# A change to a kernel

A Trainium2 kernel in Tile. Each change is traced through the code before it is run; then its result is given, and at the end why.

## The inputs

From the reference program:

~~~python
D_MODEL = 1024
BATCH = 1
SEQ = 256
DEPTH = 1
HEAD_DIM = 64
ATTN_HEADS = 8
ATTN_WIDTH = ATTN_HEADS * HEAD_DIM
ROPE_DIM = HEAD_DIM // 4
ROPE_THETA = 500000.0
DILATED_PATTERNS = ((128, 1), (512, 4), (2048, 16))
HG_HEADS = 4
HG_EXPAND = 128
HG_VDIM = 128
HG_KDIM = HG_HEADS * HG_EXPAND
HG_WIDTH = HG_HEADS * HG_VDIM
HG_CHUNK = 64
MIX_WIDTH = ATTN_WIDTH + HG_WIDTH
IN_SIZES = (ATTN_WIDTH, ATTN_WIDTH, ATTN_WIDTH, HG_KDIM, HG_KDIM, HG_WIDTH, HG_WIDTH)
IN_COLS = sum(IN_SIZES)
D_FF = 2816
EPS = 1e-6
NEG_INF = -1e30
DEPTH_2 = 2
CHUNK = 64
D_A = D_MODEL // 2
S5_H = 16
S5_G = D_A // S5_H
S5_P = 64
DT_MIN = 1e-3
DT_MAX = 1e-1
D_B = D_MODEL - D_A
POOL_WINDOWS = (2, 4, 8, 16)
POOL_GROUPS = len(POOL_WINDOWS)
POOL_C = D_B // POOL_GROUPS
SB_HEADS = 16
SB_HEAD_DIM = D_MODEL // SB_HEADS
SB_BLOCK = 128
N_EXPERTS = 16
N_EXPERT_GROUPS = 4
EXPERTS_PER_GROUP = N_EXPERTS // N_EXPERT_GROUPS
TOP_K = 2
D_EXPERT = 512
PLE_DIM = 256
LN_EPS = 1e-5
F32 = jnp.float32
def setup_inputs(seed=0):
    out = dict(first_inputs(seed))
    for name, value in second_inputs(seed + 1).items():
        if name != "x":
            out[name + "_2"] = value
    return out
def setup_inputs(seed=0):
    import zlib
    import numpy as np
    out = dict(_drawn_inputs(seed))
    spreads = {}
    factors = {'q_norm': 3.985,
     'k_norm': 4.227,
     's5_lambda_re_2': 64.0,
     's5_b_re_2': 3.438,
     'ffn2_norm': 3.438,
     's5_b_im_2': 6.584,
     's5_c_re_2': 2.778,
     's5_c_im_2': 3.234,
     'ln_ffn_g_2': 2.814,
     'ln_ffn_b_2': 2.954}
    for name, (base, spread) in spreads.items():
        noise = np.random.default_rng([zlib.crc32(name.encode()), seed]).standard_normal(out[name].shape)
        drawn = base * np.exp(spread * noise) if base else spread * noise
        out[name] = jnp.asarray(drawn.astype(out[name].dtype))
    for name, factor in factors.items():
        out[name] = (out[name] * factor).astype(out[name].dtype)
    return out
~~~

## The kernel

This version passes the check below. Parts that the changes do not touch are left out, as marked.

~~~python
from contextlib import ExitStack
import concourse.bass as bass
import concourse.tile as tile
from concourse import mybir
from concourse._compat import with_exitstack
F32 = mybir.dt.float32
F32R = mybir.dt.float32r
BF = mybir.dt.bfloat16
I32 = mybir.dt.int32
AF = mybir.ActivationFunctionType
OP = mybir.AluOpType
AX = mybir.AxisListType
P = 128
D = 1024
T = 256
DFF = 2816
NE = 16
DE = 512
CAP = 64
ALPHA = 4.0 ** 0.25
NEG = -1e30
C_ROPE, C_POOL, C_IOTA = 0, 32, 96
O_UNEG, O_LT, O_HG, O_LOW, O_CNT = 0, 128, 256, 384, 400
NCST, NONCE = 160, 784
V_HGO, V_PSC, V_LB0, V_LB1, V_D, V_LRE, V_LIM, V_LDT = 0, 1, 5, 9, 13, 17, 33, 49
V_G = 65
NVEC = 153
G_FFN1, G_MIX, G_FFN2 = 8, 9, 10
RING, RING3, H3 = 11, 13, 6
SPLIT = 832
PLE = (0, 0, 0, 2, 5, 8)
S5 = ("U0 U0 O0 U1 O0 O1 U1 O1 O2 V0 O2 V0 W0 W1 O3 V1 O3 V1 W2 W3 Y0 Y0 Y1 Y1 p0 p1 Y2 Y2 P4 Y3 Y3 G0 G1 "
      "P5 G2 G3 p2 p3 P6 L0 L1 L2 L3 P7 P0 P1")
MIX = ("q0 q0 q0 q0 q0 q1 q1 q1 q1 q1 A0 A1 A0 v0 A0 A1 v0 v0 v0 h0 A1 A0 h0 A0 h0 A1 A1 h0 f0 f0 A2 f0 "
       "f0 A2 d0 i0 A3 A2 A3 i0 A2 A2 A3 A3 A3 i0 i0 r0 g0 r0 r0 r0 g0 r0 g0 r0 g0 r0 P0 g0 P1 g0 P2 P3 "
       "P4 P5")
STICK = ("V0 V0 V0 V0 Q0 Q0 Q0 Q0 A0 Q1 Q1 A0 A1 Q1 A0 Q1 A1 A0 A1 A2 Q2 Q2 A1 A2 Q2 A3 A3 A2 Q2 A3 A2 A3 "
         "A4 V1 A5 V1 A4 V1 A4 V1 A5 A4 Q3 Q3 A5 Q3 Q3 A6 A5 P0 A7 P1 A6 P2 A6 P3 A7 A6 P4 A7 A7 P5")
@with_exitstack
def transformer_kernel(ctx: ExitStack, tc: tile.TileContext, A, out, stop=None):
    nc = tc.nc
    PE, V, S, G = nc.tensor, nc.vector, nc.scalar, nc.gpsimd
    cpool = ctx.enter_context(tc.tile_pool(name="cst", bufs=1))
    hpool = ctx.enter_context(tc.tile_pool(name="h", bufs=8))
    rpool = ctx.enter_context(tc.tile_pool(name="r", bufs=RING))
    xpool = ctx.enter_context(tc.tile_pool(name="x", bufs=4))
    qpool = ctx.enter_context(tc.tile_pool(name="q", bufs=9))
    mpool = ctx.enter_context(tc.tile_pool(name="m", bufs=1))
    spool = ctx.enter_context(tc.tile_pool(name="s", bufs=7))
    psum = ctx.enter_context(tc.tile_pool(name="ps", bufs=4, space=bass.MemoryType.PSUM))
    pacc = ctx.enter_context(tc.tile_pool(name="pa", bufs=4, space=bass.MemoryType.PSUM))
    def tl(pool, tag, cols, shape, dt, name, bufs=None):
        n = 1
        for s in shape:
            n *= s
        assert n <= cols, (name, shape)
        t = pool.tile([P, cols], dt, tag=tag, name=name, bufs=bufs)
        t = t[:, :n]
        if len(shape) == 2:
            t = t.rearrange("p (a b) -> p a b", b=shape[1])
        elif len(shape) == 3:
            t = t.rearrange("p (a b c) -> p a b c", b=shape[1], c=shape[2])
        elif len(shape) == 4:
            t = t.rearrange("p (a b c d) -> p a b c d", b=shape[1], c=shape[2], d=shape[3])
        return t
    cur = {}
    def H(shape, dt=F32, name="h"):
        return tl(hpool, "h", 1024, shape, dt, name)
    def M(shape, dt=F32, name="m", wide=None):
        if wide is None and cur["both"]:
            cur["m_n"] = (cur.get("m_n", -1) + 1) % (H3 + RING3)
            wide = cur["m_n"] >= H3
        if wide:
            return tl(mpool, "r3", 1024, shape, dt, name, RING3)
        return tl(mpool, "m", 1024, shape, dt, name, H3)
    cur["both"] = True
    def X(shape, dt=F32, name="x"):
        return tl(xpool, "x", 1024, shape, dt, name)
    def XH(shape, dt=F32, name="xh"):
        return tl(xpool, "xh", 1024, shape, dt, name)
    def Q(shape, dt=F32, name="q"):
        return tl(qpool, "q", 512, shape, dt, name)
    def SM(shape, dt=F32, name="s"):
        return tl(spool, "s", 64, shape, dt, name)
    def PT(shape, name="pt"):
        return tl(psum, "t", 512, shape, F32, name)
    def PA(shape, name="pa"):
        return tl(pacc, "a", 512, shape, F32, name)
    LEAD_FIRST = [G,V,V,G]
    LEAD_MIX, LEAD_FFN, LEAD_S5, LEAD_STICK = [G, V, V, V], [G, V, V, V], [G, G, G, G], [G,G]
    LEND = [X, XH] * 4 + [H] * 4
    def fb(ap):
        return ap.bitcast(F32)
    first = XH([P], name="first")
    vec = cpool.tile([P, NVEC], F32, name="vec")
    cst = cpool.tile([P, NCST], F32, name="cst")
    xt = [H([D], name=f"x{i}") for i in range(2)]
    grow = X([D], name="rows")
    one = XH([P], name="one")[:1, :]
    V.memset(one, 1.0)
    nc.sync.dma_start(xt[0], A["x"][:P, :])
    S.dma_start(grow[:1, :], A["ln"][G_FFN1:G_FFN1 + 1, :])
    nc.sync.dma_start(xt[1], A["x"][P:, :])
    S.dma_start(first, A["first"][:, :P])
    S.dma_start(vec, A["first"][:, P:])
# ... lines 106 to 110 left out
    cm05 = cpool.tile([P, 4], F32, name="cm05")
    G.memset(cm05, -0.5)
    qkn = cpool.tile([P, 144], F32, name="qkn")
    hgm = cpool.tile([P, P], mybir.dt.uint8, name="hgm")
    low = cpool.tile([P, 16], mybir.dt.uint8, name="low")
    identr = cpool.tile([P, P], F32R, name="identr")
    ident = fb(identr)
    G.tensor_copy(identr, first)
    mone = cpool.tile([P, 1], F32R, name="mone")
    uneg = cpool.tile([P, P], F32R, name="uneg")
    oneb = cpool.tile([P, 1], BF, name="oneb")
    ltb = cpool.tile([P, P], BF, name="ltb")
    rw = cpool.tile([P, 8, NE], F32, name="rw")
    def late_constants():
        once = M([O_CNT], name="once")
        for i in (G.dma_start(once, A["once"][:, :O_CNT]), G.dma_start(cst, A["cst"]), G.dma_start(qkn, A["qkn"].to_broadcast([P, 144])),
                  G.dma_start(rw, A["router_w"])):
            after(i, cur["g"])
        G.tensor_copy(hgm, once[:, O_HG:O_HG + P])
        G.tensor_copy(low, once[:, O_LOW:O_LOW + 16])
        G.tensor_copy(uneg, once[:, O_UNEG:O_UNEG + P])
        G.memset(once[:, :1], -1.0)
        G.tensor_copy(mone, once[:, :1])
        G.memset(oneb, 1.0)
        G.tensor_copy(ltb, once[:, O_LT:O_LT + P])
    specs = []
    def rows(ap, r0, nr, c0, ncol):
        return ap[r0:r0 + nr * P, c0:c0 + ncol].rearrange("(k p) f -> p k f", p=P)
    def ffn_specs(n):
        w1, w3, w2 = A[n + "_w1"], A[n + "_w3"], A[n + "_w2"]
        for g in range(12):
            if g < 11:
                for w in (w1, w3):
                    for k in range(2):
                        specs.append(rows(w, k * 512, 4, g * 256, 256))
            if g > 0:
                for k in range(2):
                    specs.append(rows(w2, (g - 1) * 256 + k * P, 1, 0, 1024))
    def nat_specs(w, c0):
        for k in range(4):
            specs.append(rows(w, k * 256, 2, c0, 512))
    def tr_specs(w, c0):
        for k in range(2):
            specs.append(rows(w, k * 512, 4, c0, 256))
    def out_specs(w, nk=8):
        for k in range(nk):
            specs.append(rows(w, k * P, 1, 0, 1024))
# ... lines 158 to 178 left out
        def up(w, p):
            for k in range(4):
                for e in (2 * p, 2 * p + 1):
                    specs.append(rows(A[w][i, e], k * 256, 2, 0, 512))
# ... lines 183 to 197 left out
    moe_specs(0)
    for n in dict.fromkeys(STICK.split()):
        c = int(n[1])
        if n[0] == "V":
# ... lines 202 to 205 left out
    out_specs(A["sb_out"])
    moe_specs(1)
    class Stream:
        def __init__(self):
            self.n, self.pos, self.tiles, self.loads = 0, 0, [], []
            self.ring, self.third, self.lent = 0, None, {}
        def slot(self, shape, name):
            if self.n in self.lent:
                return self.lent[self.n](shape, F32, name)
            self.ring += 1
            if self.third is not None and (self.ring - self.third - 1) % (RING + RING3) < RING3:
                return tl(mpool, "r3", 1024, shape, F32, name, RING3)
            return tl(rpool, "r", 1024, shape, F32, name)
        def depth(self):
            return RING + sum(n >= self.pos for n in self.lent) + (0 if self.third is None else RING3)
        def ahead(self, n):
            while self.n < min(len(specs), self.pos + n):
                ap = specs[self.n]
                t = self.slot([ap.shape[1], ap.shape[2]], f"w{self.n}")
                self.loads.append(nc.sync.dma_start(t, ap))
                self.tiles.append(t)
                self.n += 1
        def widen(self):
            self.third = self.ring
            cur["both"] = False
        def lend(self, slots, skip=0):
            self.lent.update((self.n + skip + i, slot) for i, slot in enumerate(slots))
            self.ahead(self.depth() - 1)
        def next(self):
            self.pos += 1
            self.ahead(1 if self.n < self.pos else 0)
            t = self.tiles[self.pos - 1]
            self.ahead(self.depth() - 1)
            return t
    W = Stream()
    def wsplit(eng=V):
        t = W.next()
        sh = list(t.shape[1:])
        hi, lo = XH(sh, F32R, "whi"), X(sh, F32R, "wlo")
        a = S.activation(hi, t, AF.Copy)
        if cur.get("lead_act"):
            behind = cur["lead_act"].pop(0)
            if behind:
                after(a, behind)
        if cur.get("lead"):
            eng = cur["lead"].pop(0)
            i = eng.tensor_tensor(lo, t, fb(hi), op=OP.subtract)
            if eng is V:
                after(i, cur["hold"])
            if eng is G:
                if "pow" in cur:
                    after(i, cur["pow"])
                cur["g"] = i
            return hi, lo
        i = eng.tensor_tensor(lo, t, fb(hi), op=OP.subtract)
        if eng is V and "hold" in cur:
            after(i, cur["hold"])
        return hi, lo
    def after(i, j):
        tc.add_manual_dep(i.ins, j.ins.name, mybir.DependencyInfo(
            mybir.DependencyClass.NoSync, mybir.DependencyReason.DATA), reason="order")
    def tables(name):
        i = S.preload_act_table_set(name)
        if "act" in cur:
            after(i, cur["act"])
    def split_to(hi, lo, src, scale=1.0):
        cur["act"] = S.activation(hi, src, AF.Copy if isinstance(scale, float) else AF.Identity, scale=scale)
        if isinstance(scale, float) and scale == 1.0:
            return V.tensor_tensor(lo, src, fb(hi), op=OP.subtract)
        return V.scalar_tensor_tensor(lo, src, scale, fb(hi), op0=OP.mult, op1=OP.subtract)
    def pinned(i):
        if "pin" in cur:
            if cur["pin"] is not None:
                after(i, cur["pin"])
            cur["pin"] = i
    def mm3(o, lh, ll, rh, rl, start, stop):
        pinned(PE.matmul(o, lh, rh, start=start, stop=False))
        pinned(PE.matmul(o, lh, rl, start=False, stop=False))
        pinned(PE.matmul(o, ll, rh, start=False, stop=stop))
    def mm(o, l, r, start=True, stop=True, **kw):
        pinned(PE.matmul(o, l, r, start=start, stop=stop, **kw))
    def rpow(o, i, eps):
        n = i.shape[-1]
        t = SM([n], name="rp")
        V.tensor_scalar(t, i, eps, None, op0=OP.add)
        cur["pow"] = G.tensor_tensor(o, t, cm05[:, :n], op=OP.pow)
    def rpow_wide(o, i, eps):
        x, t = SM([i.shape[-1]], name="rx"), SM([i.shape[-1]], name="rt")
        V.tensor_scalar(x, i, eps, None, op0=OP.add)
        S.activation(o, x, AF.Ln)
        S.activation(o, o, AF.Exp, scale=-0.5)
        V.tensor_tensor(t, o, o, op=OP.mult)
        V.scalar_tensor_tensor(t, t, -0.5, x, op0=OP.mult, op1=OP.mult)
        V.scalar_tensor_tensor(o, t, 1.5, o, op0=OP.add, op1=OP.mult)
    def transposed(src, name="xT"):
        hi = [H([4, T], F32R, name + "h") for _ in range(2)]
        lo = [H([4, T], F32R, name + "l") for _ in range(2)]
# ... lines 303 to 310 left out
        return ([hi[k // 4][:, k % 4, :] for k in range(8)], [lo[k // 4][:, k % 4, :] for k in range(8)])
    def gains(row, n, behind=None):
        cur["gains"] = [H([D], name="gain") for _ in range(n)]
        for r in range(n):
            i = (nc.sync if behind else G).dma_start(cur["gains"][r], A["ln"][row + r:row + r + 1, :].to_broadcast([P, D]))
            if behind:
                after(i, behind)
    def rms_T(x, before=None):
        w = cur["gains"] if len(cur["gains"]) == 2 else [cur["gains"][0][:, j * 512:(j + 1) * 512] for j in range(2)]
        xn = [[Q([512], name="xn") for _ in range(2)] for _ in range(2)]
# ... lines 321 to 336 left out
        return transposed(xn)
    def ffn(x, next_gains, hooks={}, before=None):
        xh, xl = rms_T(x, before)
        cur["lead"] = LEAD_FFN[:] if before else LEAD_FIRST[:]
# ... lines 341 to 346 left out
        def second(*groups):
            ws = [(g, hh, hl, k) + wsplit() for g, hh, hl in groups for k in range(2)]
            for i in range(2):
                c = slice(i * P, (i + 1) * P)
                order = [(w, j) for w in ws for j in range(2)]
                for (g, hh, hl, k, wh, wl), j in order:
                        d = slice(j * 512, (j + 1) * 512)
                        mm3(acc[i][j], hh[:, k, c], hl[:, k, c], wh[:, 0, d], wl[:, 0, d],
                            g == 0 and k == 0, g == 10 and k == 1)
        prev = []
        for g in range(11):
# ... lines 358 to 373 left out
            hh, hl = Q([2, T], F32R, "hh"), Q([2, T], F32R, "hl")
            split_to(hh, hl, s)
            prev.append((g, hh, hl))
            if 0 < g < 10:
                second(prev.pop(0))
        second(*prev)
        def finish(i):
            for j in range(2):
                c = slice(j * 512, (j + 1) * 512)
                V.scalar_tensor_tensor(x[i][:, c], acc[i][j], 0.5, x[i][:, c], op0=OP.mult, op1=OP.add)
        return finish
    def natural_units(xh, xl):
        ps = [PA([512], name="nat") for _ in range(2)]
        for kk in range(4):
            wh, wl = wsplit()
            for k2 in range(2):
                k = kk * 2 + k2
                for i in range(2):
                    c = slice(i * P, (i + 1) * P)
                    mm3(ps[i], xh[k][:, c], xl[k][:, c], wh[:, k2, :], wl[:, k2, :], k == 0, k == 7)
            if kk < 3:
                yield
        return ps
    def transp_units(xh, xl):
        ws = [wsplit() for _ in range(2)]
        p = PA([2, T], name="tr")
        for sub in range(2):
            c = slice(sub * P, (sub + 1) * P)
            for k in range(8):
                wh, wl = ws[k // 4]
                mm3(p[:, sub, :], wh[:, k % 4, c], wl[:, k % 4, c], xh[k], xl[k], k == 0, k == 7)
            if sub == 0:
                yield
        return p
    def run(program, parts):
        gens = {}
        for n in program.split():
            if n not in gens:
                gens[n] = parts[n[0]](int(n[1]))
            next(gens[n], None)
        for n, g in gens.items():
            for _ in g:
                assert False, n
    def whole(units):
        try:
            while True:
                next(units)
        except StopIteration as e:
            return e.value
    def natural(xh, xl):
        return whole(natural_units(xh, xl))
    def transp(xh, xl):
        return whole(transp_units(xh, xl))
    class Project:
        def __init__(self, n=8):
            self.acc = [[PA([512], name="oacc") for _ in range(2)] for _ in range(2)]
            self.k, self.n = 0, n
        def add(self, *chunks):
            ws = [wsplit() for _ in chunks]
            for i in range(2):
                order = [(n, j) for n in range(len(chunks)) for j in range(2)]
                for n, j in order:
                        mh, ml = chunks[n]
                        c = slice(j * 512, (j + 1) * 512)
                        k = self.k + n
                        mm3(self.acc[i][j], mh[:, i * P:(i + 1) * P], ml[:, i * P:(i + 1) * P],
                            ws[n][0][:, 0, c], ws[n][1][:, 0, c], k == 0, k == self.n - 1)
            self.k += len(chunks)
        def finish(self, x, scale):
            def f(i):
                for j in range(2):
                    c = slice(j * 512, (j + 1) * 512)
                    V.scalar_tensor_tensor(x[i][:, c], x[i][:, c], scale, self.acc[i][j], op0=OP.mult, op1=OP.add)
                return x[i][:, :512], x[i][:, 512:]
            return f
    def project_out(chunks, x, scale, last=3):
        pr = Project(len(chunks))
        for c in chunks[:-last]:
            pr.add(c)
        pr.add(*chunks[-last:])
        return pr.finish(x, scale)
    def mixer(x, before):
        xh, xl = rms_T(x, before)
        cur["lead"] = LEAD_MIX[:]
# ... lines 458 to 509 left out
        G.tensor_scalar(negm, count, 0.0, NEG, op0=OP.is_equal, op1=OP.mult)
        av = M([2, 512], name="av")
        hi = M([2, 512], name="hi")
        def values(d):
            def f(c):
                ps = yield from natural_units(xh, xl)
                for i in range(2):
                    S.copy(d[:, i, :], ps[i])
            return f
# ... lines 519 to 565 left out
        V.tensor_scalar(lb[:, 1], lb[:, 0], -1.0, 1.0, op0=OP.mult, op1=OP.add)
        def queries(_):
            for g in range(2):
                p = yield from transp_units(xh, xl)
                S.copy(hq[:, 2 * g:2 * g + 2, :], p)
                if g == 0:
                    yield
        def gates(_):
            for g in range(2):
                p = yield from transp_units(xh, xl)
                cur["act"] = S.activation(a[:, 2 * g:2 * g + 2, :], p, AF.Sigmoid)
                if g == 0:
                    yield
# ... lines 579 to 665 left out
        pj = []
        def project(k):
            if not pj:
                pj.append(Project())
            pj[0].add(*(chunks[j] for j in ((k,) if k < 5 else (5, 6, 7))))
            yield
        run(MIX, {"q": qk, "v": values(av), "i": values(hi), "h": queries, "f": gates, "d": decays, "A": attention,
                  "r": recurrence, "g": outputs, "P": project})
        return pj[0].finish(x, 1.0)
    def cmul(orr, oi, ar, ai, br, bi, tmp, eng=None):
        e = eng or V
        e.tensor_tensor(tmp[0], ar, br, op=OP.mult)
        e.tensor_tensor(tmp[1], ai, bi, op=OP.mult)
        e.tensor_tensor(orr, tmp[0], tmp[1], op=OP.subtract)
        e.tensor_tensor(tmp[0], ar, bi, op=OP.mult)
        e.tensor_tensor(tmp[1], ai, br, op=OP.mult)
        return e.tensor_tensor(oi, tmp[0], tmp[1], op=OP.add)
    def s5_prep(pr):
# ... lines 684 to 692 left out
        def bcast(q):
            return q[:, :, None].to_broadcast([P, 16, 32])
# ... lines 695 to 727 left out
        def powers():
            cmul(*pw[1], lbr, lbi, lbr, lbi, t, G)
            cmul(*pw[2], *pw[1], lbr, lbi, t, G)
            cmul(*pw[3], *pw[1], *pw[1], t, G)
            G.tensor_tensor(r4, mag, mag, op=OP.mult)
            G.tensor_tensor(r4, r4, r4, op=OP.mult)
            cmul(*un[0], cs, sn, cs, sn, t, G)
            cmul(*un[1], *un[0], *un[0], t, G)
# ... lines 736 to 748 left out
                        G.tensor_copy(pr["ws"][o][:, ri, :, 3 - n, :], cur_[ri][:, 4 * o:4 * o + 4, :])
# ... lines 750 to 776 left out
        def outputs():
            pr["cy"] = [M([2, 16, 32], name="cy", wide=n < 2) for n in range(4)]
            c = pr["bc"][1]
            for n in range(4):
                tmp = M([2, 16, 32], name="ctmp", wide=True)
                tmp = [tmp[:, 0], tmp[:, 1]]
                cy = pr["cy"][n]
                cmul(cy[:, 0], cy[:, 1], c[:, 0], c[:, 1], bcast(pw[n][0]), bcast(pw[n][1]), tmp, G)
                V.tensor_scalar(cy[:, 1], cy[:, 1], -1.0, None, op0=OP.mult)
        def tables():
            E = pr["E"] = [M([16, 64], name="er", wide=True), M([16, 64], name="ei", wide=True)]
            tmp = M([2, 16, 32], name="etmp", wide=True)
            tmp = [tmp[:, 0], tmp[:, 1]]
            G.memset(E[0][:, :, 0:1], 1.0)
            G.memset(E[1][:, :, 0:1], 0.0)
            u = un[1]
            for k in range(6):
                n = 1 << k
                tt = [q[:, :, :n] for q in tmp]
                ub = [q[:, :, None].to_broadcast([P, 16, n]) for q in u]
                cmul(E[0][:, :, n:2 * n], E[1][:, :, n:2 * n], E[0][:, :, :n], E[1][:, :, :n], ub[0], ub[1], tt, G)
                if k < 5:
                    w = un[k % 2]
                    cmul(*w, *u, *u, t, G)
                    u = w
            R4 = pr["R4"] = M([16, 64], name="r4", wide=True)
            V.tensor_copy(R4, r4[:, :, None].to_broadcast([P, 16, 64]))
            V.memset(R4[:, :, 0:1], 0.0)
        return {0: [params], 1: [powers], 2: [inputs], 4: [kernels(0)], 5: [kernels(1)], 6: [kernels(2)],
                7: [kernels(3)], 8: [outputs], 9: [tables]}
    def s5_pool(x, pr, before):
        for i in range(2):
            before(i)
        xh, xl = transposed(x)
# ... lines 811 to 878 left out
        def inputs(c):
            p = yield from transp_units(xh, xl)
            S.copy(us[:, c], p)
            uT.append(us[:, c])
        def pool_inputs(c):
            p = yield from transp_units(xh, xl)
            vT.append(Q([2, T], name="vT"))
            S.copy(vT[c], p)
# ... lines 887 to 889 left out
        def pool(g):
            p = PT([T], name="pool")
            mm(p, pw[:, g, :], pooled[g])
            split_to(mh[1][:, g, :], ml[1][:, g, :], p, vec[:, V_PSC + g:V_PSC + g + 1])
            yield
        def gelu(o):
            y = yg[o // 2][:, o % 2, :]
            S.activation(y, y, AF.Gelu_apprx_tanh)
            split_to(yh[:, o, :], yl[:, o, :], y)
            yield
# ... lines 900 to 913 left out
        po = []
        def project(n):
            if not po:
                po.append(Project())
            po[0].add(*((mh[k // 4][:, (k % 4), :], ml[k // 4][:, (k % 4), :]) for k in ((n,) if n != 1 else (1, 2, 3))))
            yield
        run(S5, {"U": inputs, "V": pool_inputs, "O": octet, "W": windows, "Y": output, "p": pool, "G": gelu, "L": glu,
                 "P": project})
        return po[0].finish(x, ALPHA)
    def ln_stats(halves, eps):
        st = SM([2, 6], name="bst")
        mv = SM([2], name="bmv")
        r = SM([2], name="brs")
        for j in range(2):
            cur["bn"] = V.bn_stats(st[:, j, :], halves[j])
        V.bn_aggr(mv, st.rearrange("p a b -> p (a b)"))
        rpow(r[:, 0:1], mv[:, 1:2], eps)
        cur["hold"] = V.scalar_tensor_tensor(r[:, 1:2], mv[:, 0:1], -1.0, r[:, 0:1], op0=OP.mult, op1=OP.mult)
        return r[:, 0:1], r[:, 1:2], mv[:, 0:1]
    def column(row, k):
        return vec[:, V_G + 8 * row + k:V_G + 8 * row + k + 1]
    def layer_norm_T(x, before, row, eps, then=None):
        qs, hi, lo = [[], []], [], []
        def allocate():
            hi.extend(H([4, T], F32R, "xTh") for _ in range(2))
            lo.extend(H([4, T], F32R, "xTl") for _ in range(2))
        def split(i):
            tk = slice(i * P, (i + 1) * P)
            for kk in range(2):
                split_to(hi[kk][:, :, tk], lo[kk][:, :, tk], qs[i][kk])
        def chunks():
            return ([hi[k // 4][:, k % 4, :] for k in range(8)], [lo[k // 4][:, k % 4, :] for k in range(8)])
        def later():
            allocate()
            split(0)
            split(1)
            return chunks(), (hi, lo)
        if not then:
            allocate()
        for i in range(2):
            halves = before(i)
            r, m, _ = ln_stats(halves, eps)
            cur["z"] = S.activation(x[i][:, :512], halves[0], AF.Identity, scale=r, bias=m)
            cur["zv"] = V.tensor_scalar(x[i][:, 512:], halves[1], r, m, op0=OP.mult, op1=OP.add)
        for i in range(2):
            if then:
                then(-1 - i, qs)
            for kk in range(2):
                p = PT([4, P], name="xTp")
                for k in range(4):
                    cur["xTp"] = PE.transpose(p[:, k, :], x[i][:, (4 * kk + k) * P:(4 * kk + k + 1) * P], ident)
                q = Q([4, P], name="xTq")
                qs[i].append(q)
                for k in range(4):
                    g, b = column(row, 4 * kk + k), column(row + 1, 4 * kk + k)
                    if kk and not (then and i == 0):
                        a = V.tensor_scalar(q[:, k, :], p[:, k, :], g, b, op0=OP.mult, op1=OP.add)
                        if not then:
                            cur["hold"] = a
                    else:
                        cur["q"] = S.activation(q[:, k, :], p[:, k, :], AF.Identity, scale=g, bias=b)
            if then:
                then(i, qs)
            else:
                split(i)
        if then:
            then(2, qs)
            return later
        return chunks()
    def layer_norm_out(before, eps):
        g, b = cur["gains"]
        o = [H([D], name="o") for _ in range(2)]
        halves = [before(i) for i in range(2)]
        stats = [ln_stats(halves[i], eps) for i in range(2)]
        for i in range(2):
            r, m, mean = stats[i]
            c = slice(SPLIT, D)
            S.activation(o[i][:, c], halves[i][1][:, SPLIT - 512:], AF.Identity, scale=r, bias=m)
            G.tensor_tensor(o[i][:, c], o[i][:, c], g[:, c], op=OP.mult)
            G.tensor_tensor(o[i][:, c], o[i][:, c], b[:, c], op=OP.add)
            for c, h in ((slice(0, 512), halves[i][0]), (slice(512, SPLIT), halves[i][1][:, :SPLIT - 512])):
                after(V.scalar_tensor_tensor(o[i][:, c], h, mean, g[:, c], op0=OP.subtract, op1=OP.mult), cur["bn"])
            for c in (slice(0, SPLIT),):
                V.scalar_tensor_tensor(o[i][:, c], o[i][:, c], r, b[:, c], op0=OP.mult, op1=OP.add)
                nc.sync.dma_start(out[i * P:(i + 1) * P, c], o[i][:, c])
            nc.sync.dma_start(out[i * P:(i + 1) * P, SPLIT:], o[i][:, SPLIT:])
    def onehot(rk, q):
        oh = Q([2, 4 * CAP], F32R, "oh")
        iota = cst[:, C_IOTA:C_IOTA + CAP][:, None, :].to_broadcast([P, 4, CAP])
        for t in range(2):
            V.tensor_tensor(oh[:, t, :].rearrange("p (e s) -> p e s", s=CAP), iota,
                            rk[:, t, 4 * q:4 * q + 4, None].to_broadcast([P, 4, CAP]), op=OP.is_equal)
        return oh
    def router(p, parts):
# ... lines 1008 to 1017 left out
        def better(v, n):
            ge, gt = Q([n, 4, 4], name="ge"), Q([n, 4, 4], name="gt")
            a, b = v[:, :, None, :].to_broadcast([P, n, 4, 4]), v[:, :, :, None].to_broadcast([P, n, 4, 4])
            V.tensor_tensor(ge, a, b, op=OP.is_ge)
            V.tensor_tensor(gt, a, b, op=OP.is_gt)
            V.copy_predicated(ge.rearrange("p n a b -> p n (a b)"), low[:, None, :].to_broadcast([P, n, 16]),
                              gt.rearrange("p n a b -> p n (a b)"))
            c = SM([n, 4], name="better")
            V.tensor_reduce(c.rearrange("p n a -> p (n a)"), ge.rearrange("p n a b -> p (n a) b"), axis=AX.X, op=OP.add)
            return c
# ... lines 1028 to 1031 left out
        V.tensor_scalar(one, one, 0.5, None, op0=OP.is_lt)
        ob = spool.tile([P, 2, NE], BF, tag="ob", name="ob", bufs=2)
# ... lines 1034 to 1050 left out
        ci = spool.tile([P, 1], I32, tag="ci", name="ci", bufs=2)
        V.tensor_copy(ci, cn)
        V.tensor_tensor(sc, sc, ob, op=OP.mult)
        ws = SM([2], name="wsum")
        V.tensor_reduce(ws, sc, axis=AX.X, op=OP.add)
# ... lines 1056 to 1058 left out
        V.tensor_scalar(late, rk, float(CAP), None, op0=OP.is_ge)
# ... lines 1060 to 1074 left out
    def ple_projection(i, pro):
# ... lines 1076 to 1078 left out
        def part(t, j):
            def f(act, pe=None):
                c = slice(j * 512, (j + 1) * 512)
                p = PA([512], name="pro")
                for k in range(2):
                    a = PE.matmul(p, pt[:, k, t * P:(t + 1) * P], pj[k][:, 0, c], start=k == 0, stop=k == 1)
                    if pe:
                        after(a, cur[pe])
                a = S.activation(pro[t][:, c], p, AF.Copy, scale=1.0 / ALPHA)
                after(a, cur[act])
            return f
        return [part(t, j) for t in range(2) for j in range(2)]
    def moe_layer(i, x, before, row, eps, next_gains):
        pro = [M([D], name="pro") for _ in range(2)]
        nh = [M([D], F32R, "nh") for _ in range(2)]
        nl = [M([D], F32R, "nl") for _ in range(2)]
        parts = ple_projection(i, pro)
        xg = {}
        def gather(q, oh):
            xs = [H([4, T], name="xg") for _ in range(2)]
            for k2 in range(4):
                p = PT([2, T], name="xgp")
                for s in range(2):
                    k = 2 * k2 + s
                    for n, (t, src) in enumerate(((0, nh), (0, nl), (1, nh), (1, nl))):
                        mm(p[:, s, :], src[t][:, k * P:(k + 1) * P],
                           oh[q][:, t, :],
# ... lines 1106 to 1141 left out
        def up(p, h, chunks=range(4)):
            for kk in chunks:
                ws = [W.next() for _ in range(2)]
                for k2 in range(2):
                    k = 2 * kk + k2
                    for e in range(2):
                        c = (p % 2) * P + e * 64
                        mm(h[e * 64:(e + 1) * 64, :], xg[p // 2, k][:, c:c + 64], ws[e][:, k2, :],
                           start=k == 0, stop=k == 7)
        def hidden(h1, h3):
            s = Q([512], name="es")
            S.activation(s, h1, AF.Silu)
            V.tensor_tensor(s, s, h3, op=OP.mult)
            return s
        def hidden_T(s):
            ht = PT([4, P], name="ehT")
            for f in range(4):
                pinned(PE.transpose(ht[:, f, :], s[:, f * P:(f + 1) * P], ident))
            hT = Q([4, P], name="ehTs")
            S.copy(hT, ht)
            return hT
        def down(p, hT, sg):
            ys = [PT([512], name="ey") for _ in range(2)]
            y = [(Q([512], F32R, "yh"), Q([512], F32R, "yl")) for _ in range(2)]
            def part(f, j, ws):
                for e in range(2):
                    mm(ys[j][e * 64:(e + 1) * 64, :], hT[:, f, e * 64:(e + 1) * 64],
                       ws[e][:, 0, j * 512:(j + 1) * 512], start=f == 0, stop=f == 3)
            if p < 7:
                for f in range(4):
                    ws = [W.next() for _ in range(2)]
                    for j in range(2):
                        part(f, j, ws)
                for j in range(2):
                    split_to(*y[j], ys[j], sg)
            else:
                wf = [[W.next() for _ in range(2)] for _ in range(4)]
                for j in range(2):
                    for f in range(4):
                        part(f, j, wf[f])
                    split_to(*y[j], ys[j], sg)
            return y
        def combine(p, y, o):
            if p < last:
                for t in range(2):
                    cs = [PT([512], name="early") for _ in range(2)]
                    for n in range(2):
                        for j in range(2):
                            mm(cs[j], o[:, t * P:(t + 1) * P], y[j][n], start=n == 0, stop=n == 1)
                    for j in range(2):
                        d = slice(j * 512, (j + 1) * 512)
                        if p == 0:
                            V.tensor_copy(x[t][:, d], cs[j])
                        else:
                            V.tensor_tensor(x[t][:, d], x[t][:, d], cs[j], op=OP.add)
            else:
                for j, t in ((j, t) for j in range(2) for t in range(2)):
                    for n in range(2):
                        mm(comb[t][j], o[:, t * P:(t + 1) * P], y[j][n], start=p == last and n == 0,
                           stop=p == 7 and n == 1, skip_group_check=True)
        last = len(PLE) - 3
        acc = [[PA([512], name="gacc") for _ in range(2)] for _ in range(2)]
        def gate(k):
            wh, wl = wsplit(G)
            for t in range(2):
                for j in range(2):
                    c = slice(j * 512, (j + 1) * 512)
                    tk = slice(t * P, (t + 1) * P)
                    mm3(acc[t][j], xTh[k][:, tk], xTl[k][:, tk], wh[:, 0, c], wl[:, 0, c], k == 0, k == 7)
        def embedding():
            for t in range(2):
                for j in range(2):
                    c = slice(j * 512, (j + 1) * 512)
                    g = Q([512], name="pg")
                    S.activation(g, acc[t][j], AF.Sigmoid)
                    V.tensor_tensor(g, g, pro[t][:, c], op=OP.mult)
                    V.tensor_tensor(x[t][:, c], x[t][:, c], g, op=OP.add)
        def residual():
            for kk in range(2):
                yT = [Q([2, T], name="yT") for _ in range(2)]
                for n in range(2):
                    c = slice(2 * n, 2 * n + 2)
                    V.tensor_tensor(yT[n], fb(whole_h[kk])[:, c], fb(whole_l[kk])[:, c], op=OP.add)
                for t in range(2):
                    pn = PT([4, P], name="yn")
                    for k in range(4):
                        pinned(PE.transpose(pn[:, k, :], yT[k // 2][:, k % 2, t * P:(t + 1) * P], ident))
                    d = slice(kk * 512, (kk + 1) * 512)
                    V.tensor_tensor(x[t][:, d], x[t][:, d], pn.rearrange("p a b -> p (a b)"), op=OP.add)
        def collect():
            for t in range(2):
                xs = XH([D], F32R, "acch"), X([D], F32R, "accl")
                split_to(*xs, x[t])
                for part in xs:
                    for j in range(2):
                        mm(comb[t][j], identr, part[:, j * 512:(j + 1) * 512], start=False, stop=False,
                           skip_group_check=True)
        cur["pin"] = None
# ... lines 1240 to 1244 left out
        for p in range(8):
            if p == 4:
                del cur["pin"]
                v = nc.values_load(ci[0:1, 0:1], min_val=0, max_val=T)
                with tc.If(v > CAP):
                    overflow(i, x, nh, nl, late, row)
                cur["pin"] = None
            if p == 0:
                h1 = PT([512], name="h1")
                up(1, h1)
            if p % 2 and p < 7:
                oh.append(onehot(rk, (p + 1) // 2))
                gather((p + 1) // 2, oh)
            if p == 1:
                x[:] = [H([D], name="acc") for _ in range(2)]
            if p == last + 1:
                residual()
                comb = [[PA([512], name="comb") for _ in range(2)] for _ in range(2)]
            if p > 0:
                combine(p - 1, y, o)
            if p == 7:
                collect()
            hT = hidden_T(s)
            o, sg = slots_T(oh, sc, p)
            if 0 < p < 7:
                h1 = PT([512], name="h1")
                up(p + 1, h1)
            if p == 7:
                gains(*next_gains, W.loads[W.pos + 7])
            y = down(p, hT, sg)
            if p == 0:
                (xTh, xTl), (whole_h, whole_l) = xT()
            if p <= last:
                for k in range(*PLE[p + 1:p + 3]):
                    gate(k)
            if p == last:
                embedding()
            if p < 7:
                h3 = PT([512], name="h3")
                up(p + 1, h3)
                s = hidden(h1, h3)
        combine(7, y, o)
        del cur["pin"]
        return lambda t: comb[t]
    def overflow(i, x, nh, nl, late, row):
        xf = [XH([D], name="of") for _ in range(2)]
        for t in range(2):
            V.tensor_tensor(xf[t], fb(nh[t]), fb(nl[t]), op=OP.add)
        xT = [XH([4, T], name="ofT") for _ in range(2)]
        for k in range(8):
            p = PT([2, P], name="ofp")
            for t in range(2):
                PE.transpose(p[:, t, :], xf[t][:, k * P:(k + 1) * P], ident)
            S.activation(xT[k // 4][:, k % 4, :], p.rearrange("p a b -> p (a b)"), AF.Identity,
                         scale=column(row, k), bias=column(row + 1, k))
        for e in range(NE):
            hT = X([4, T], name="ofh")
            for f2 in range(2):
                hs = []
                for w in ("moe_w1", "moe_w3"):
                    p = PT([2, T], name="ofh")
                    ws = [X([4, T], name="ofw") for _ in range(2)]
                    for k in range(2):
                        nc.sync.dma_start(ws[k], rows(A[w][i, e], k * 512, 4, f2 * 256, 256))
                    for s in range(2):
                        for k in range(8):
                            mm(p[:, s, :], ws[k // 4][:, k % 4, s * P:(s + 1) * P], xT[k // 4][:, k % 4, :],
                               start=k == 0, stop=k == 7)
                    hs.append(p)
                h = hT[:, 2 * f2:2 * f2 + 2, :]
                S.activation(h, hs[0], AF.Silu)
                V.tensor_tensor(h, h, hs[1], op=OP.mult)
            w2 = [x_([D], name="of2") for x_ in (X, X, XH, XH)]
            for f in range(4):
                nc.sync.dma_start(w2[f], A["moe_w2"][i, e, f * P:(f + 1) * P, :])
            for t in range(2):
                ys = [PT([512], name="ofy") for _ in range(2)]
                for f in range(4):
                    for j in range(2):
                        mm(ys[j], hT[:, f, t * P:(t + 1) * P], w2[f][:, j * 512:(j + 1) * 512],
                           start=f == 0, stop=f == 3)
                for j in range(2):
                    c = slice(j * 512, (j + 1) * 512)
                    V.scalar_tensor_tensor(x[t][:, c], ys[j], late[:, t, e:e + 1], x[t][:, c],
                                           op0=OP.mult, op1=OP.add)
    def stick(x, before, row, eps):
        xh, xl = layer_norm_T(x, before, row, eps)
        cur["lead"] = LEAD_STICK[:]
        cur["lead_act"] = [None] * 2 + [cur["act"]] * 2
        for t in range(2):
            for n, op in enumerate((OP.mult, OP.add)):
                G.tensor_tensor(x[t], x[t], cur["gains"][n], op=op)
        tables("natural_log_exp_and_others")
        kT = [M([4, T], name="skT") for _ in range(2)]
        qT = [M([4, T], name="sqT") for _ in range(2)]
        av = [M([D], name="sv") for _ in range(2)]
        oh, ol = {}, {}
        def values(c):
            ps = yield from natural_units(xh, xl)
            for t in range(2):
                S.copy(av[t][:, c * 512:(c + 1) * 512], ps[t])
        def queries(c):
            p = yield from transp_units(xh, xl)
            S.activation(qT[c // 2][:, 2 * (c % 2):2 * (c % 2) + 2, :], p, AF.Copy, scale=0.125)
            yield
            p = yield from transp_units(xh, xl)
            S.copy(kT[c // 2][:, 2 * (c % 2):2 * (c % 2) + 2, :], p)
        pr_ = []
        def project(k):
            if not pr_:
                pr_.append(Project(8))
            ks = (k,) if k < 5 else (5, 6, 7)
            pr_[0].add(*((oh[j // 4][:, j % 4, :], ol[j // 4][:, j % 4, :]) for j in ks))
            yield
        def pair(pr):
            kk = kT[pr // 4][:, pr % 4, :]
            qq = qT[pr // 4][:, pr % 4, :]
# ... lines 1362 to 1371 left out
            def causal(t):
                G.affine_select(t[:, 0:3:2, :], t[:, 0:3:2, :], pattern=[[0, 2], [1, P]], base=0,
                                channel_multiplier=-1, compare_op=OP.is_gt, fill=0.0)
# ... lines 1375 to 1382 left out
            for h in range(2):
                for n, t in enumerate(parts[h]):
                    mm(z[h], uneg, t, start=False, stop=False, skip_group_check=True)
                    mm(z[h][:, 1, :], mone.to_broadcast([P, P]), t[:, 2, :], start=False, stop=n == 1, skip_group_check=True)
                S.activation(w[h], z[h], AF.Exp)
                causal(w[h])
                yield
            for n, (b, c) in enumerate(((0, 0), (0, 1), (1, 2))):
                for h in range(2):
                    v = slice((2 * pr + h) * 64, (2 * pr + h + 1) * 64)
                    mm(po[min(n, 1)][h * 64:(h + 1) * 64, :], av[b][:, v], w[h][:, c, :], start=False,
                       stop=n != 1, skip_group_check=True)
            if pr % 4 == 0:
                oh[pr // 4], ol[pr // 4] = H([4, T], F32R, "soh"), H([4, T], F32R, "sol")
            for i in range(2):
                tk = slice(i * P, (i + 1) * P)
                split_to(oh[pr // 4][:, pr % 4, tk], ol[pr // 4][:, pr % 4, tk], po[i])
        run(STICK, {"V": values, "Q": queries, "A": pair, "P": project})
        return pr_[0].finish(x, ALPHA)
    def dump(x):
        for i in range(2):
            nc.sync.dma_start(out[i * P:(i + 1) * P, :], x[i])
    W.ahead(RING)
    def both(f):
        f(0)
        f(1)
        dump(xt)
    f = ffn(xt, (G_MIX, 1), {1: [late_constants]})
    if stop == "ffn1":
        return both(f)
    f = mixer(xt, f)
    if stop == "mix":
        return both(f)
    prep = {}
    f = ffn(xt, None, s5_prep(prep), f)
    if stop == "ffn2":
        return both(f)
    f = s5_pool(xt, prep, f)
    W.widen()
    eps = (1e-5, 1e-5 / ALPHA ** 2)
    f = moe_layer(0, xt, f, 0, eps[0], (2, 2))
    f = stick(xt, f, 2, eps[1])
    f = moe_layer(1, xt, f, 4, eps[0], (6, 2))
    layer_norm_out(f, eps[1])
def _constants():
    import numpy as np
    c = np.zeros((P, NCST), np.float32)
# ... lines 1430 to 1467 left out
    def put(c, m):
        v[:, c:c + m.shape[0]] = m.T
# ... lines 1470 to 1496 left out
def kernel(**inputs):
# ... lines 1498 to 1503 left out
    for name, a in _arrays({k: _np.asarray(v) for k, v in inputs.items()}).items():
        arrays[f"in_{name}"] = a
        aps[name] = nc.dram_tensor(f"in_{name}", a.shape, mybir.dt.from_np(a.dtype), kind="ExternalInput").ap()
    o = nc.dram_tensor("out_0", (T, D), F32, kind="ExternalOutput").ap()
# ... lines 1508 to 1512 left out
~~~

## The check

Each version is built for the chip and then run in the instruction-level simulator with its race detector on. The run must end, and the outputs must be finite and agree with the reference within bounds. A version can fail by a data race, a semaphore race, a deadlock, NaN or inf, wrong values, a read of memory that it has not written, or a refusal by the build. The simulator fills memory that was never written with NaN and refuses most reads of bytes that still belong to an earlier tile. Tile gives a tile its slot at its first write; tiles of one tag take their slots in the order in which the code first writes them, while other ready work may be reordered; a deadlock over slots is found when the kernel is built.

## Change 1, to the kernel above

~~~diff
--- before.py
+++ after.py
@@ -34,7 +34,7 @@
 MIX = ("q0 q0 q0 q0 q0 q1 q1 q1 q1 q1 A0 A1 A0 v0 A0 A1 v0 v0 v0 h0 A1 A0 h0 A0 h0 A1 A1 h0 f0 f0 A2 f0 "
        "f0 A2 d0 i0 A3 A2 A3 i0 A2 A2 A3 A3 A3 i0 i0 r0 g0 r0 r0 r0 g0 r0 g0 r0 g0 r0 P0 g0 P1 g0 P2 P3 "
        "P4 P5")
-STICK = ("V0 V0 V0 V0 Q0 Q0 Q0 Q0 A0 Q1 Q1 A0 A1 Q1 A0 Q1 A1 A0 A1 A2 Q2 Q2 A1 A2 Q2 A3 A3 A2 Q2 A3 A2 A3 "
+STICK = ("V0 V0 R0 V0 V0 Q0 Q0 Q0 Q0 A0 Q1 Q1 A0 A1 Q1 A0 Q1 A1 A0 A1 A2 Q2 Q2 A1 A2 Q2 A3 A3 A2 Q2 A3 A2 A3 "
          "A4 V1 A5 V1 A4 V1 A4 V1 A5 A4 Q3 Q3 A5 Q3 Q3 A6 A5 P0 A7 P1 A6 P2 A6 P3 A7 A6 P4 A7 A7 P5")
 @with_exitstack
 def transformer_kernel(ctx: ExitStack, tc: tile.TileContext, A, out, stop=None):
@@ -87,7 +87,7 @@
     def PA(shape, name="pa"):
         return tl(pacc, "a", 512, shape, F32, name)
     LEAD_FIRST = [G,V,V,G]
-    LEAD_MIX, LEAD_FFN, LEAD_S5, LEAD_STICK = [G, V, V, V], [G, V, V, V], [G, G, G, G], [G,G]
+    LEAD_MIX, LEAD_FFN, LEAD_S5 = [G, V, V, V], [G, V, V, V], [G, G, G, G]
     LEND = [X, XH] * 4 + [H] * 4
     def fb(ap):
         return ap.bitcast(F32)
@@ -209,6 +209,7 @@
         def __init__(self):
             self.n, self.pos, self.tiles, self.loads = 0, 0, [], []
             self.ring, self.third, self.lent = 0, None, {}
+            self.held = False
         def slot(self, shape, name):
             if self.n in self.lent:
                 return self.lent[self.n](shape, F32, name)
@@ -235,14 +236,17 @@
             self.pos += 1
             self.ahead(1 if self.n < self.pos else 0)
             t = self.tiles[self.pos - 1]
-            self.ahead(self.depth() - 1)
+            if not self.held:
+                self.ahead(self.depth() - 1)
             return t
     W = Stream()
     def wsplit(eng=V):
+        if cur.get("ready"):
+            return cur["ready"].pop(0)
         t = W.next()
         sh = list(t.shape[1:])
         hi, lo = XH(sh, F32R, "whi"), X(sh, F32R, "wlo")
-        a = S.activation(hi, t, AF.Copy)
+        a = cur["whi"] = S.activation(hi, t, AF.Copy)
         if cur.get("lead_act"):
             behind = cur["lead_act"].pop(0)
             if behind:
@@ -257,7 +261,7 @@
                     after(i, cur["pow"])
                 cur["g"] = i
             return hi, lo
-        i = eng.tensor_tensor(lo, t, fb(hi), op=OP.subtract)
+        i = cur["wlo"] = eng.tensor_tensor(lo, t, fb(hi), op=OP.subtract)
         if eng is V and "hold" in cur:
             after(i, cur["hold"])
         return hi, lo
@@ -382,9 +386,18 @@
                 c = slice(j * 512, (j + 1) * 512)
                 V.scalar_tensor_tensor(x[i][:, c], acc[i][j], 0.5, x[i][:, c], op0=OP.mult, op1=OP.add)
         return finish
-    def natural_units(xh, xl):
+    def natural_units(xh, xl, halves=0):
         ps = [PA([512], name="nat") for _ in range(2)]
-        for kk in range(4):
+        ws = [wsplit() for _ in range(halves)]
+        for i in range(2):
+            c = slice(i * P, (i + 1) * P)
+            for kk, (wh, wl) in enumerate(ws):
+                for k2 in range(2):
+                    k = kk * 2 + k2
+                    mm3(ps[i], xh[k][:, c], xl[k][:, c], wh[:, k2, :], wl[:, k2, :], k == 0, k == 7)
+        for _ in range(halves):
+            yield
+        for kk in range(halves, 4):
             wh, wl = wsplit()
             for k2 in range(2):
                 k = kk * 2 + k2
@@ -1088,7 +1101,7 @@
                 after(a, cur[act])
             return f
         return [part(t, j) for t in range(2) for j in range(2)]
-    def moe_layer(i, x, before, row, eps, next_gains):
+    def moe_layer(i, x, before, row, eps, next_gains, ahead=0):
         pro = [M([D], name="pro") for _ in range(2)]
         nh = [M([D], F32R, "nh") for _ in range(2)]
         nl = [M([D], F32R, "nl") for _ in range(2)]
@@ -1176,10 +1189,15 @@
                     split_to(*y[j], ys[j], sg)
             else:
                 wf = [[W.next() for _ in range(2)] for _ in range(4)]
+                if ahead:
+                    cur["ready"] = [wsplit() for _ in range(ahead)]
                 for j in range(2):
                     for f in range(4):
                         part(f, j, wf[f])
-                    split_to(*y[j], ys[j], sg)
+                    lo = split_to(*y[j], ys[j], sg)
+                    if ahead:
+                        after(cur["act"], cur["whi"])
+                        after(lo, cur["wlo"])
             return y
         def combine(p, y, o):
             if p < last:
@@ -1218,14 +1236,10 @@
                     V.tensor_tensor(x[t][:, c], x[t][:, c], g, op=OP.add)
         def residual():
             for kk in range(2):
-                yT = [Q([2, T], name="yT") for _ in range(2)]
-                for n in range(2):
-                    c = slice(2 * n, 2 * n + 2)
-                    V.tensor_tensor(yT[n], fb(whole_h[kk])[:, c], fb(whole_l[kk])[:, c], op=OP.add)
                 for t in range(2):
                     pn = PT([4, P], name="yn")
                     for k in range(4):
-                        pinned(PE.transpose(pn[:, k, :], yT[k // 2][:, k % 2, t * P:(t + 1) * P], ident))
+                        pinned(PE.transpose(pn[:, k, :], whole[kk][:, k, t * P:(t + 1) * P], ident))
                     d = slice(kk * 512, (kk + 1) * 512)
                     V.tensor_tensor(x[t][:, d], x[t][:, d], pn.rearrange("p a b -> p (a b)"), op=OP.add)
         def collect():
@@ -1249,6 +1263,7 @@
                 with tc.If(v > CAP):
                     overflow(i, x, nh, nl, late, row)
                 cur["pin"] = None
+                W.held = False
             if p == 0:
                 h1 = PT([512], name="h1")
                 up(1, h1)
@@ -1258,7 +1273,6 @@
             if p == 1:
                 x[:] = [H([D], name="acc") for _ in range(2)]
             if p == last + 1:
-                residual()
                 comb = [[PA([512], name="comb") for _ in range(2)] for _ in range(2)]
             if p > 0:
                 combine(p - 1, y, o)
@@ -1269,7 +1283,7 @@
             if 0 < p < 7:
                 h1 = PT([512], name="h1")
                 up(p + 1, h1)
-            if p == 7:
+            if p == 7 and next_gains:
                 gains(*next_gains, W.loads[W.pos + 7])
             y = down(p, hT, sg)
             if p == 0:
@@ -1278,11 +1292,17 @@
                 for k in range(*PLE[p + 1:p + 3]):
                     gate(k)
             if p == last:
+                whole = [X([4, T], name="whole") for _ in range(2)]
+                for kk in range(2):
+                    V.tensor_tensor(whole[kk], fb(whole_h[kk]), fb(whole_l[kk]), op=OP.add)
                 embedding()
             if p < 7:
+                W.held = p == 3
                 h3 = PT([512], name="h3")
                 up(p + 1, h3)
                 s = hidden(h1, h3)
+                if p == last:
+                    residual()
         combine(7, y, o)
         del cur["pin"]
         return lambda t: comb[t]
@@ -1329,18 +1349,20 @@
                                            op0=OP.mult, op1=OP.add)
     def stick(x, before, row, eps):
         xh, xl = layer_norm_T(x, before, row, eps)
-        cur["lead"] = LEAD_STICK[:]
-        cur["lead_act"] = [None] * 2 + [cur["act"]] * 2
-        for t in range(2):
-            for n, op in enumerate((OP.mult, OP.add)):
-                G.tensor_tensor(x[t], x[t], cur["gains"][n], op=op)
+        cur["lead_act"] = [cur["act"]] * 2
         tables("natural_log_exp_and_others")
         kT = [M([4, T], name="skT") for _ in range(2)]
         qT = [M([4, T], name="sqT") for _ in range(2)]
         av = [M([D], name="sv") for _ in range(2)]
         oh, ol = {}, {}
+        def residual(_):
+            gains(row, 2, W.loads[-1])
+            for t in range(2):
+                for n, op in enumerate((OP.mult, OP.add)):
+                    G.tensor_tensor(x[t], x[t], cur["gains"][n], op=op)
+            yield
         def values(c):
-            ps = yield from natural_units(xh, xl)
+            ps = yield from natural_units(xh, xl, 0 if c else 2)
             for t in range(2):
                 S.copy(av[t][:, c * 512:(c + 1) * 512], ps[t])
         def queries(c):
@@ -1397,7 +1419,7 @@
             for i in range(2):
                 tk = slice(i * P, (i + 1) * P)
                 split_to(oh[pr // 4][:, pr % 4, tk], ol[pr // 4][:, pr % 4, tk], po[i])
-        run(STICK, {"V": values, "Q": queries, "A": pair, "P": project})
+        run(STICK, {"V": values, "Q": queries, "A": pair, "P": project, "R": residual})
         return pr_[0].finish(x, ALPHA)
     def dump(x):
         for i in range(2):
@@ -1420,7 +1442,7 @@
     f = s5_pool(xt, prep, f)
     W.widen()
     eps = (1e-5, 1e-5 / ALPHA ** 2)
-    f = moe_layer(0, xt, f, 0, eps[0], (2, 2))
+    f = moe_layer(0, xt, f, 0, eps[0], None, 2)
     f = stick(xt, f, 2, eps[1])
     f = moe_layer(1, xt, f, 4, eps[0], (6, 2))
     layer_norm_out(f, eps[1])
~~~

### Trace

1. Hunks in order.
- `STICK` gains `R0` after two `V0`; `LEAD_STICK` goes.
- `Stream.held` stops `next()` from prefetching.
- `wsplit` serves `cur["ready"]` first and records `cur["whi"]`, `cur["wlo"]`.
- `natural_units` gets `halves` (tag `a`, PSUM).
- `moe_layer` gets `ahead`; `down(7)` splits two weights early (tags `xh`, `x`) and adds order edges.
- `residual` reads new `whole` tiles (tag `x`) in place of four `yT` (tag `q`), and moves from p=4 to the end of p=3.
- `W.held` is True from the p=3 `h3` step until after the `If`.
- The stick gains (tag `h`, two slots) are loaded in part `R`; `x` is scaled there. `moe_layer(0, ...)` passes `None, 2`.

2. Weight order. `for n in dict.fromkeys(STICK.split())` now also meets `R0`. The branches after `if n[0] == "V":` are left out. Names starting with A and P already pass through that loop, and parts A and P take no stick specs of their own (P's come from `out_specs(A["sb_out"])`). Would R add specs? The printed lines show no branch for it, so no shift is assumed. In `down(7)`, `wf` takes eight tiles, then `ahead` takes two: the next specs are V0's first two, since `moe_specs(0)` comes before the stick specs. `values(0)` pops those two with `pop(0)`, in order. The list is then empty and falsy, so the third `wsplit` calls `W.next()` again. Order is kept.

3. Generator counts. For V0, `halves` is 2: the first call does both splits and k=0..3 for both `ps`, then yields. The second call yields again. The third handles kk=2 and yields since 2 < 3; the fourth handles kk=3 and returns. That makes four entries, and `STICK` still has four `V0`. For V1, `halves` is 0, so `ws` is empty, and there are three yields plus the return, as before. `R0` runs to its single yield; `run` then drains it, and the drain loop gets StopIteration, so the assertion is not met.

4. PSUM flags. `ps[0]` gets start at k=0, then k=1..3; `ps[1]` gets the same, in its own bank. Later k=4..7 come without start, and stop falls at k=7. The Trainium skill's page on PSUM says that a first matmul clears bits only in its own bank and the quadrants it writes. Each tile is a full 2 KiB bank, so neither group disturbs the other.

5. Slots of `xh` and `x` around `down(7)`. Each tag has four. `collect()` takes two of each (`acch`, `accl`), then the early splits take two more. Earlier holders are gate or overflow tiles whose readers come before. Would the two ready pairs, held across `layer_norm_T`, block anything? `layer_norm_T` takes H, Q, SM and PT, not X or XH. The kk=2 split takes the slots of collect's tiles, which are released after `mm(comb..., part...)`. No cycle appears.

6. Order edges. `after(cur["act"], cur["whi"])` puts the `yh` activation behind the weight copy, both on ScalarE. The copy needs its weight load and an XH slot. The load was issued long before: depth is 11+13=24 and 23 are kept ahead. Neither need depends on `y`. `after(lo, cur["wlo"])` needs `wlo` on VectorE. If `cur["lead"]` were still full, `wlo` would be stale and on G. The printed lead lists have four entries or fewer, and `wsplit` pops one per call until empty; eight gate splits alone lie between S5 and this point. So `eng` is V and `wlo` is fresh. The edge to `cur["hold"]` points back to an earlier instruction.

7. `whole`. The name also belongs to the outer function `whole(units)`; the assignment makes it local to `moe_layer`. The printed body does not call the function, and `residual` first runs after the assignment. At p=3, `range(*PLE[4:6])` is 5..7, so the `x` slots hold wl4..wl7. `whole[0]` and `whole[1]` take those of gates 4 and 5, whose matmuls come earlier in the pinned PE order. Each `V.tensor_tensor` writes [128,4,256] from two SBUF inputs of the same shape, at partition 0. `residual` reads `[:, k, t*P:(t+1)*P]`, all written. Both tiles are read before the `If`, so for these two slots overflow's X tiles wait only on earlier transposes.

8. Does moving `residual` change the sum? At p=3, `combine(2)` has already accumulated into `x`. `embedding()` adds to `x`, then `residual` adds `pn`. Overflow's `scalar_tensor_tensor` then adds its term. At p=4 `combine(3)` goes to `comb`, since 3 < last is false. `collect` reads `x` at p=7. All terms are additive, so only rounding order changes. PT tiles: `hidden(h1, h3)` is traced before the `yn` tiles, and the `ey` pair is read by `split_to`, so the four-slot tag keeps moving.

9. `held`. At p=3, `up(4, h3)` calls `next` 8 times, and `n - pos` falls from 23 to 15. `self.ahead(1 if self.n < self.pos else 0)` does nothing, while every tile index `pos-1` exists. After the `If` it is False; the next `W.next()` loads nine tiles. Their slots belong to tiles 24 positions back, already consumed. In the second MoE the end of `specs` is clipped by `min`, and `W.loads[W.pos + 7]` is still present at p=7 because prefetching resumed.

10. H slots in stick. `layer_norm_T` holds four and `x` two; the gains take the last two, formerly the last gathered `xg`, whose reader `up(7)` ran at p=6. `gains` runs before `G.tensor_tensor(x[t], ..., cur["gains"][n])`, so the bytes are written, from the same `A["ln"]` rows 2 and 3. The DMA is ordered behind `W.loads[-1]`. Is that load blocked? With pos past the two ready tiles, the last load is pos+22, whose slot belonged to tile pos-2, the first ready tile. Its readers `whi` and `wlo` are traced in `down(7)`. No cycle. `soh` and `sol` take the gain slots after the G operations, which wait on the gains loads and on the layer norm's work on `x`. `pr_[0].finish` reads `x` after the scaling.

11. `lead_act` now holds two entries of the last split activation. The ready splits skip it, so V0's third and fourth splits use it, both traced later. With `lead` removed, those subtractions are on VectorE behind `cur["hold"]`, an earlier instruction. `layer_norm_out` still gets gains from `(6, 2)`, as `next_gains` is truthy there.

12. Weighing. No printed line shows a read without a writer or a slot cycle. The riskiest new access is `residual`'s read of `whole` in tag `x`, next to overflow's reuse. It is closed by `residual()` running at the end of p=3, before the `If`. A lesser risk is the gains load behind `W.loads[-1]`, closed by the slot count in step 10. The left-out spec branches for `R0` remain the main unseen point. The forecast is a pass.

Verdict before the run: it passes the check (chance of passing: 87 in 100).

### Result

The version passed the check. It also gave the right result on a Trainium2 chip.

## Why change 1 passed

A near version deadlocked:

~~~text
DeadlockException: Deadlock detected!
Tile ofw_7747 (needed by I-7706, BassTileConditionalBlock from kernel.py::1263) is waiting for a slot of tag 'x' of pool 'x' (bufs=4); only 2 of that tag's slots are held (by whole_7652, whole_7653), but this control-flow block can't start until as many are free as its body uses.
Tile w332_9753 (needed by I-9754, InstDMACopy from kernel.py::226) is waiting for a slot of tag 'r' of pool 'r' (bufs=11); all of that tag's slots are held by w308_7540, w309_7542, w323_9735, w324_9737, w325_9739, w326_9741, w327_9743, w328_9745, w329_9747, w330_9749, w331_9751.
[cut]
~~~

From that version to this one:

~~~diff
--- before.py
+++ after.py
@@ -1274,5 +1274,4 @@
                 x[:] = [H([D], name="acc") for _ in range(2)]
             if p == last + 1:
-                residual()
                 comb = [[PA([512], name="comb") for _ in range(2)] for _ in range(2)]
             if p > 0:
@@ -1303,4 +1302,6 @@
                 up(p + 1, h3)
                 s = hidden(h1, h3)
+                if p == last:
+                    residual()
         combine(7, y, o)
         del cur["pin"]
~~~

The fragile place is the pair of `whole` tiles in tag `x`. They are written at `p == last`, where `last` is 3, just before the `If` of `p == 4`, whose body `overflow` takes `ofh`, `ofw` and `of2` tiles from the same four-slot tag.

The deciding rule is in the message: the control-flow block "can't start until as many are free as its body uses". In the near version `residual()`, the reader of `whole`, stood under `if p == last + 1:`, after the `If` in code order. The block waited for slots held by `whole_7652` and `whole_7653`, and their release waited for transposes behind the block. The stuck load `w332_9753` and the eleven held `r` slots are likely a consequence, since weight readers also stand behind the block.

In this version `if p == last:` followed by `residual()` ends trip 3. All the transposes that read `whole[kk]` then precede the block, so both slots come free without it.

The kernel before the change also called `residual()` after the `If`. What protected it was its storage: it read `whole_h` and `whole_l` from tag `h` and made its `yT` tiles in tag `q` afterwards. The printed `overflow` takes no tile from either tag. The pass on the chip was run. The near version was never built into a program, so nothing of it reached a chip.

The trace in hindsight. The forecast was right. Step 7 decided it: "Both tiles are read before the `If`", and step 12 named the same access as the riskiest. The recounts hold: gates 5, 6 and 7 at p=3, a lead of 23 falling to 15, nine tiles reloaded, and a 24-slot period that puts load pos+22 on tile pos-2. 

Step 2 rested on the left-out branches of the spec loop; the passing result settles that `R0` does not disturb the weight order. Step 10's claim that the gains take the slots of the last `xg` is a likely reading, since no run printed that assignment; the pass settles only that no slot cycle arises there.

To carry over. When a change puts a tile into a tag and a conditional body that does not use that tile takes all of that tag's slots for its own tiles, check that every use of that tile comes before the block in code order, because the block can't start until as many slots are free as its body uses.
